# A change to a kernel

A Trainium2 kernel in raw Bass. Each change is traced through the code before it is run; then its result is given, and at the end why.

## The inputs

From the reference program:

~~~python
D_MODEL = 1024
BATCH = 1
SEQ = 256
DEPTH = 2
DEC_BATCH = 8
DEC_SEQ = 8
PAST_LEN = 2048
PAGE_SIZE = 128
D_RNN = D_MODEL
N_RNN_HEADS = 16
RNN_BLOCK = D_RNN // N_RNN_HEADS
RG_CONV_W = 4
RG_C = 8.0
D_CONV = D_MODEL
CC_CONV_W = 31
D_FF = 2816
N_EXPERTS = 8
TOP_K = 2
D_FF_EXPERT = 1408
N_DENSE = (DEPTH + 1) // 2
N_MOE = DEPTH // 2
D_IN = 2 * D_RNN + 2 * D_CONV + 2 * D_MODEL
EPS = 1e-6
kernel_name = "hybrid_rglru_conformer_adaln_moe_step"
_drawn_inputs = setup_inputs
def setup_inputs(seed: int = 0) -> dict:
    key = jax.random.key(seed)
    ks = iter(jax.random.split(key, 48))
    nrm = lambda shape, s: jax.random.normal(next(ks), shape, jnp.float32) * s
    D = D_MODEL
    u = jax.random.uniform(next(ks), (DEPTH, D_RNN), jnp.float32, 0.9, 0.999)
    a0 = u ** (1.0 / RG_C)
    rg_lambda = jnp.log(a0) - jnp.log1p(-a0)
    return {
        "x_prompt": nrm((BATCH, SEQ, D), 1.0),
        "x_sample": nrm((DEC_BATCH, DEC_SEQ, D), 1.0),
        "c_prompt": nrm((BATCH, D), 1.0),
        "c_sample": nrm((DEC_BATCH, D), 1.0),
        "state_rglru_h": nrm((DEPTH, DEC_BATCH, D_RNN), 0.5),
        "state_rglru_conv": nrm((DEPTH, DEC_BATCH, RG_CONV_W - 1, D_RNN), 1.0),
        "state_cconv": nrm((DEPTH, DEC_BATCH, CC_CONV_W - 1, D_CONV), 0.5),
        "ada_w": nrm((DEPTH, D, 6 * D), 0.5 * D ** -0.5),
        "ada_b": nrm((DEPTH, 6 * D), 0.02),
        "norm1_g": 1.0 + nrm((DEPTH, D), 0.02),
        "norm2_g": 1.0 + nrm((DEPTH, D), 0.02),
        "w_in": nrm((DEPTH, D, D_IN), D ** -0.5),
        "rg_conv_w": nrm((DEPTH, RG_CONV_W, D_RNN), RG_CONV_W ** -0.5),
        "rg_conv_b": nrm((DEPTH, D_RNN), 0.02),
        "rg_wa": nrm((DEPTH, N_RNN_HEADS, RNN_BLOCK, RNN_BLOCK), RNN_BLOCK ** -0.5),
        "rg_ba": nrm((DEPTH, D_RNN), 0.02),
        "rg_wx": nrm((DEPTH, N_RNN_HEADS, RNN_BLOCK, RNN_BLOCK), RNN_BLOCK ** -0.5),
        "rg_bx": nrm((DEPTH, D_RNN), 0.02),
        "rg_lambda": rg_lambda,
        "w_branch_a": nrm((DEPTH, D_RNN, D), D_RNN ** -0.5),
        "cc_dw_w": nrm((DEPTH, CC_CONV_W, D_CONV), CC_CONV_W ** -0.5),
        "cc_dw_b": nrm((DEPTH, D_CONV), 0.02),
        "cc_ln_g": 1.0 + nrm((DEPTH, D_CONV), 0.02),
        "cc_ln_b": nrm((DEPTH, D_CONV), 0.02),
        "w_branch_b": nrm((DEPTH, D_CONV, D), D_CONV ** -0.5),
        "b_branch_b": nrm((DEPTH, D), 0.02),
        "w_out": nrm((DEPTH, D, D), D ** -0.5),
        "ffn_w_gate": nrm((N_DENSE, D, D_FF), D ** -0.5),
        "ffn_w_up": nrm((N_DENSE, D, D_FF), D ** -0.5),
        "ffn_w_down": nrm((N_DENSE, D_FF, D), D_FF ** -0.5),
        "moe_router_w": nrm((N_MOE, D, N_EXPERTS), D ** -0.5),
        "moe_router_b": nrm((N_MOE, N_EXPERTS), 0.01),
        "moe_w_gate": nrm((N_MOE, N_EXPERTS, D, D_FF_EXPERT), D ** -0.5),
        "moe_w_up": nrm((N_MOE, N_EXPERTS, D, D_FF_EXPERT), D ** -0.5),
        "moe_w_down": nrm((N_MOE, N_EXPERTS, D_FF_EXPERT, D), D_FF_EXPERT ** -0.5),
        "final_norm_g": 1.0 + nrm((D,), 0.02),
    }
def setup_inputs(seed=0):
    import zlib
    import numpy as np
    out = dict(_drawn_inputs(seed))
    spreads = {}
    factors = {'rg_ba': 8.0, 'rg_bx': 3.862, 'final_norm_g': 2.953}
    for name, (base, spread) in spreads.items():
        noise = np.random.default_rng([zlib.crc32(name.encode()), seed]).standard_normal(out[name].shape)
        drawn = base * np.exp(spread * noise) if base else spread * noise
        out[name] = __import__('jax').numpy.asarray(drawn.astype(out[name].dtype))
    for name, factor in factors.items():
        out[name] = (out[name] * factor).astype(out[name].dtype)
    return out
~~~

## The kernel

This version passes the check below. Parts that the changes do not touch are left out, as marked.

~~~python
from contextlib import ExitStack
from functools import partial
import concourse.bass as bass
from concourse import mybir
F32 = mybir.dt.float32
F32R = mybir.dt.float32r
BF16 = mybir.dt.bfloat16
I32 = mybir.dt.int32
ALU = mybir.AluOpType
ACT = mybir.ActivationFunctionType
AX = mybir.AxisListType
P = 128
DEPTH = 2
D = 1024
NT = D // P
TP = 256
# ... lines 17 to 24 left out
NE = 8
FE = 1408
NFE = FE // P
# ... lines 28 to 46 left out
LOW_N = [sum(ON_POOL[k] == ON_POOL[c] and not PLAIN[k] for k in range(c + 1)) for c in range(NCHUNK)]
HI_N = [sum(not PLAIN[k] for k in range(c + 1)) for c in range(NCHUNK)]
ADA0_SLOT = (0, 1, 2, 3, 3, 0, 4, 0, 4, 0, 4, 4)
ADA0_AFTER = (0, 0, 0, 0, 4, 4, 5, 6, 7, 8, 9, 11)
ADA0_LANDED = tuple(16 * sum(ADA0_SLOT[u] == ADA0_SLOT[s] for u in range(s + 1)) for s in range(NSLICE))
ADA1_LANDED = tuple(16 * (sum(z == s % 2 for z in ADA0_SLOT) + s // 2 + 1) for s in range(NSLICE))
MCH = 8 * 352
MPER = 12
GW, DW = FE // 4, D // 4
# ... lines 56 to 62 stand in the diff
for _l in range(DEPTH):
    for _name, _w in (("n1g", NT), ("n2g", NT), ("rgw", KR * NT), ("rgb", NT), ("ba", NT), ("bx", NT),
                      ("lam", NT), ("ccw", KC * NT), ("ccb", NT), ("lng", NT), ("lnb", NT), ("bbb", NT),
                      ("adab", 48), ("h0", NT * NB)):
        _COL[_name, _l] = _n
        _n += _w
for _name, _w in (("fg", NT), ("c", NT * NSEQ), ("wr", NT * NE), ("br", NE)):
# ... lines 70 to 74 left out
for _name, _w in (("ident", P), ("tri", P), ("iota", P), ("sel", NSEQ), ("jlt", NE * NE), ("eidx", NE),
                  ("blk", NBLK)):
# ... lines 77 to 83 left out
def build(nc, stream, ada, moe, cols_d, cst_d, wrg_d, x_d, rc_d, cc_d, y_o, h_o, rc_o, cc_o):
    with ExitStack() as ctx:
# ... lines 86 to 88 left out
        def place(name, shape, dt, offset=None):
            size = 2 if dt == BF16 else 4
            for n in shape[1:]:
                size *= n
            if offset is None:
                offset = at[0]
                at[0] += (size + 31) // 32 * 32
            return nc.alloc_sbuf_tensor_at(name, shape, dt, offset=offset)
# ... lines 97 to 104 left out
        small = place("small", [P, 8, DEPTH, NT], F32)
        mod = [place(f"mod{l}", [P, 48, NSEQ], F32) for l in range(DEPTH)]
        assert at[0] - o_csil >= NG * DW * 4
# ... lines 108 to 115 left out
        nbi = place("nbi", [P, 2], I32)
        pick2 = place("pick2", [P, 2 * NSEQ], F32)
        ebi = place("ebi", [P, NBLK + NLAST], I32)
# ... lines 119 to 121 left out
        assert NSEQ * PC <= T
# ... lines 123 to 140 left out
        assert 2 * T * 4 <= 3072 and o_tmp + 3072 + NT * T * 4 <= o_ring
# ... lines 142 to 150 left out
        assert 2 * T * 4 + NT * NB * PC * 4 <= NT * T * 4
        prod = place("prod", [P, 2, NB // 2 * TS, KC], F32)
        assert at[0] <= 229344, at[0]
        h_hi = place("h_hi", [P, NF, T], F32R, o_arena)
        h_lo = place("h_lo", [P, NF, T], F32R, o_arena + NF * T * 4)
        assert o_arena + 2 * NF * T * 4 <= o_a
        NA = 4
        assert NA * 512 == 2 * D and o_arena + 49152 <= o_a
        adas = [[place(f"ada0_{i}", [P, NT, 512], F32, o) for i, o in enumerate(
# ... lines 160 to 164 left out
        o_e = o_arena + 2 * NT * FE * 4
        o_s = o_ring + 4 * NFE * DW * 4
        hn = place("hn", [P, NT, T], F32, o_xn)
        acc = place("acc", [P, NT, T], F32, o_xn)
        route = place("route", [P, 2560], F32, o_xn + 10240)
        gsil = place("gsil", [P, NG, GW], F32, o_xn + 10240)
        hT = place("hT", [P, NG, NFE, GS], F32, o_xn + 10240 + 4224)
        assert o_xn + 10240 + 2 * 4224 <= o_tmp
        hn_tok = place("hn_tok", [P, 3, D], F32, o_tmp)
# ... lines 174 to 186 stand in the diff
        assert o_e + 5120 + 3840 <= 229344 and o_e >= o_v
        picked = place("picked", [P, NG, DW], F32, o_tmp)
        rows_d = nc.dram_tensor("token_rows", (T * 4, DW), F32, kind="Internal").ap()
        y = place("y", [P, NG, DW], F32, o_csil)
        ps = [ctx.enter_context(nc.psum_tensor(f"ps{i}", [P, 512], F32)) for i in range(8)]
        def col(name, l, i):
            n = _COL[name, l] if l is not None else _COL[name]
            return cols[:, bass.ds(n + i, 1)]
# ... lines 195 to 197 left out
        def ct(name, w):
            return cst[:, _CST[name]:_CST[name] + w]
        ident = ct("ident", P)
# ... lines 201 to 265 left out
        acc_zero = sem("acc_zero")
        m_done = sem("m_done")
# ... lines 268 to 270 left out
        rows_ready = sem("rows_ready")
        moe_step = sem("moe_step")
        rows_out = sem("rows_out")
        now_ready = sem("now_ready")
        now_seen = sem("now_seen")
        picked_landed = sem("picked_landed")
        xs_ready = sem("xs_ready")
        gsil_ready = sem("gsil_ready")
        hT_ready = sem("hT_ready")
        y_ready = sem("y_ready")
        wt_ready = sem("wt_ready")
        sc_done = sem("sc_done")
        acc_done = sem("acc_done")
# ... lines 284 to 298 left out
        def split_ready(e, c):
            if PLAIN[c]:
                e.wait_ge(chunk_done, c + 1)
            elif ON_POOL[c]:
# ... lines 303 to 315 left out
        def bank_free(e, c):
# ... lines 317 to 323 left out
            elif j < BB:
                e.wait_ge(evac_done, evac_n(p))
            elif j < WO:
                e.wait_ge(tm_made, NT * l + j - BB + 1)
            elif j < PER_LAYER:
                e.wait_ge(x_upd, 2 * NT * l + j - WO + 1)
            elif j % 2 == 0:
# ... lines 331 to 336 left out
        R_SEL, R_P, R_T, R_W, R_C, R_N, R_BASE = 0, 24, 48, 64, 88, 112, 144
# ... lines 338 to 340 left out
        R_S = 2440
        block = ctx.enter_context(nc.Block())
        @block.sync
        def _(e):
# ... lines 345 to 404 left out
            def fetch_gate(ex):
                for q in range(4):
                    e.dma_start(gbuf[:, q, :, :].rearrange("p k f -> p (k f)"), moe[ex * MPER + 2 * q]
                                ).then_inc(g_landed, 16)
            def fetch_up(ex):
                for q in range(4):
                    e.dma_start(ubuf[:, q, :, :].rearrange("p k f -> p (k f)"), moe[ex * MPER + 2 * q + 1]
                                ).then_inc(u_landed, 16)
            def fetch_down(ex):
                for q in range(4):
                    e.dma_start(dbuf[:, q, :, :].rearrange("p f d -> p (f d)"), moe[ex * MPER + 8 + q]
                                ).then_inc(d_landed, 16)
            e.wait_ge(out_done, DEPTH * STORES)
            e.wait_ge(m_ready, 2 * NT)
            fetch_gate(0)
            e.wait_ge(chunk_done, NCHUNK)
            fetch_down(0)
            e.wait_ge(stat_done, 8)
            fetch_up(0)
            for t, m in enumerate(TT):
                e.wait_ge(hn_part, 2 * t + 2)
# ... lines 426 to 450 stand in the diff
            e.wait_ge(out_done, DEPTH * STORES + 16 * NT)
        @block.gpsimd
        def _(e):
            e.memset(ones[:], 1.0).then_inc(const_ready, 1)
            e.memset(eps[:], EPS).then_inc(const_ready, 1)
            e.memset(csil[:], 0.0).then_inc(const_ready, 1)
            def low(a, b):
                for c in range(a, b):
# ... lines 459 to 462 left out
                    e.tensor_tensor(wlo[:, s, :], raw[:, s, :], whi[:, s, :].bitcast(F32), ALU.subtract
# ... lines 464 to 467 left out
            def product(l, h):
# ... lines 469 to 474 left out
                window = bass.AP(a.tensor, a.offset, [list(a.ap[0]), [PC + TS, NB // 2], [1, TS], [1, KC]])
# ... lines 476 to 502 left out
            e.wait_ge(norm_ready, NT)
            low(4, 9)
            mixer(0, 9)
            c1 = C_LAYER[1]
            e.wait_ge(chunk_done, c1)
            pads()
            e.wait_ge(norm_ready, 3 * NT)
# ... lines 510 to 517 stand in the diff
                e.wait_ge(now_ready, n + 1)
                e.sem_inc(now_seen, 1)
                for g in range(groups):
                    e.indirect_dma_start(out=picked[:, g, :], out_offset=None, in_=rows_d[:, :],
# ... lines 522 to 534 stand in the diff
                e.matmul(out, w[0], x2[0], start=start, stop=False)
                e.matmul(out, w[0], x2[1], start=False, stop=False)
                return e.matmul(out, w[1], x2[0], start=False, stop=stop)
            def wtile(s, u):
                return whi[:, s, u * P:(u + 1) * P], wlo[:, s, u * P:(u + 1) * P]
            def main(a, b, xs, ready=None):
                for c in range(a, b):
# ... lines 542 to 544 left out
                    for k in range(NT):
                        if ready is not None and c == a:
                            e.wait_ge(*ready(k))
# ... lines 548 to 563 left out
            def plain(a, b, buf, ready=None):
                for c in range(a, b):
# ... lines 566 to 568 left out
                    for k in range(NT):
                        if c == a and ready is not None:
                            e.wait_ge(*ready(k))
# ... lines 572 to 608 left out
            def spread_lanes(buf, done, bank):
                e.matmul(ps[bank][:, 0:T], ones[:], buf[:], start=True, stop=True).then_inc(done, 1)
# ... lines 611 to 614 left out
            e.sem_inc(ada_turned, 1)
# ... lines 616 to 623 left out
            for l in range(DEPTH):
# ... lines 625 to 679 left out
                if l == 0:
# ... lines 681 to 701 left out
                    for m in range(NT):
                        for k in range(NF - 4, NF):
# ... lines 704 to 709 left out
                            elif k == NF - 1:
# ... lines 711 to 713 left out
            for t, m in enumerate(TT):
                for k in range(NT):
                    n = _COL["wr"] + k * NE
                    mm = e.matmul(ps[0][0:m, t * NE:(t + 1) * NE], hn[:, k, t * P:t * P + m],
                                  cols[:, n:n + NE], start=k == 0, stop=k == NT - 1)
            mm.then_inc(r_pe, 1)
            for t, m in enumerate(TT):
# ... lines 721 to 726 left out
            for t in range(4):
                for u in range(3 if t == 0 else t):
                    w = ones[:] if t == 0 or u < t - 1 else ct("tri", P)
                    mm = e.matmul(ps[1][:, t * NE:(t + 1) * NE], w, sel[:, u * NE:(u + 1) * NE], start=u == 0,
# ... lines 731 to 733 left out
            for n in range(2):
                for t, m in enumerate(TT):
                    hit = R_HIT + (3 * n + t) * P
                    inn = R_IN + (3 * n + t) * NGRP
                    mm = e.matmul(ps[0][:, 0:NGRP], route[0:m, hit:hit + P], route[0:m, inn:inn + NGRP],
# ... lines 739 to 741 left out
            nbig = e.value_load(nbi[0:1, 0:1], min_val=NE - NLAST, max_val=NBLK)
            e.wait_ge(hn_part, 6)
            e.wait_ge(r_dve, 4)
            for t, m in enumerate(TT):
                for n in range(4):
                    bank, at_ = (2, n * 64) if t == 2 else (3 + 4 * (n // 2), n % 2 * TP + t * P)
                    mm = e.matmul(ps[bank][:, at_:at_ + m], route[0:m, R_V + 3 * n + t:R_V + 3 * n + t + 1].broadcast_to(
# ... lines 749 to 755 stand in the diff
                                      wt[32 * j:32 * j + 32, g, :], start=g == 0, stop=g == groups - 1)
                        if g == groups - 1:
                            mm.then_inc(sc_done, 1)
            def product(buf, g):
                for k in range(NT):
                    for j in range(4):
# ... lines 762 to 803 stand in the diff
            links = [0]
            def link(ins):
                links[0] += 1
                ins.then_inc(act_c, 1)
                e.wait_ge(act_c, links[0])
            def high(c):
                s = c % RING
# ... lines 811 to 816 left out
            def evac(c, out, func, **more):
                e.wait_ge(chunk_done, c + 1)
                e.activation(out, ps[c % RING][:, 0:T], func, **more).then_inc(evac_done, 1)
# ... lines 820 to 829 left out
            def square(n, i):
                if n == 4:
                    e.wait_ge(x_final, i + 1)
                elif n:
# ... lines 834 to 860 left out
            e.sem_inc(row_copied, 1)
            e.sem_inc(mod_copied, 1)
# ... lines 863 to 866 left out
            for l in range(DEPTH):
                link(e.activation(small[:, 0, l, :], cv("lam", l, NT), ACT.Abs))
            for l in range(DEPTH):
                e.activation(small[:, 1, l, :], small[:, 0, l, :], ACT.Exp, scale=-1.0).then_inc(csil_ready, 1)
# ... lines 871 to 875 left out
            for l in range(DEPTH):
# ... lines 877 to 894 left out
                for j in range(GB):
                    if j < XR and j % 2 == 0:
                        gate(j // 2)
                    elif XR <= j < GA:
                        short_in(j - XR)
                    elif j >= GA:
                        evac(b + j, sga[:, j - GA, :], ACT.Sigmoid)
                    high(b + j + RING)
                    if l == 0:
                        if j == 1:
                            ada_copy(NA)
                        elif j == 2:
                            mod_copy(0, NA)
                        elif j == 3:
                            ada_copy(NA + 1)
                        elif j < 28 and j % 4 == 1:
                            mod_copy(0, NA + 1 + (j - 4) // 4)
                        elif j < 28 and j % 4 == 3:
                            ada_copy(NA + 2 + (j - 4) // 4)
                    for i in RG_AT[l].get(j, ()):
                        for w, (buf, name) in enumerate(((ab, "ba"), (bb, "bx"))):
# ... lines 916 to 985 left out
                if l == 0:
# ... lines 987 to 996 left out
                            mod_copy(1, NSLICE + g)
                        if j == 3 and g < 11:
                            ada_copy(NSLICE + 1 + g)
                    mod_copy(1, 2 * NSLICE - 1)
                    for c in range(DN + RING, DN + NF):
                        high(c)
# ... lines 1003 to 1009 stand in the diff
            for t, m in enumerate(TT):
                for h in range(2):
                    e.activation(hn_tok[0:m, t, :].rearrange("p (j k c) -> p k j c", j=4, c=32)[:, 4 * h:4 * h + 4],
                                 ps[2 + 2 * t + h][0:m, :].rearrange("p (k j c) -> p k j c", j=4, c=32), ACT.Copy
                                 ).then_inc(hn_part, 1)
            e.wait_ge(routed, 1)
            nbig = e.value_load(nbi[0:1, 0:1], min_val=NE - NLAST, max_val=NBLK)
            e.wait_ge(r_pe, 5)
            e.activation(row[:, :, TP:T], ps[2][:, 0:4 * 64].rearrange("p (n t) -> p n t", n=4), ACT.Copy
                         ).then_inc(rows_ready, 1)
# ... lines 1020 to 1039 stand in the diff
        def _(e):
            links = [0]
            def link(ins):
                links[0] += 1
                ins.then_inc(dve_c, 1)
                e.wait_ge(dve_c, links[0])
            def low(n, out, hi, src):
                return e.tensor_tensor(out, src, hi.bitcast(F32), ALU.subtract)
# ... lines 1048 to 1099 left out
            def tap(out, src, w, b, k, acc, lag):
                if k == 0:
                    if conv_n[0]:
                        e.wait_ge(conv_step, conv_n[0] - (min(lag, 2) - 1))
                    ins = e.tensor_scalar(acc, src, w, b, ALU.mult, ALU.add)
                else:
                    e.wait_ge(conv_step, conv_n[0] - (lag - 1))
                    ins = e.scalar_tensor_tensor(out=out, in0=src, scalar=w, in1=acc, op0=ALU.mult, op1=ALU.add)
# ... lines 1108 to 1124 left out
            def short_pair(l, p):
# ... lines 1126 to 1135 left out
                e.sem_inc(xc_ready, 1)
# ... lines 1137 to 1150 left out
                e.wait_ge(mod_ready, 4 * l + (1 if b <= 16 else 4))
            def residual(l, k, i, src, last):
                part = samples(tmp[:, i % 2, :])
                e.tensor_tensor(part, samples(src), bc_t(mod[l][:, k + i, 1:]), ALU.mult).then_inc(dve_c, 1)
                links[0] += 1
                e.scalar_tensor_tensor(out=x[:, i, 0:TP], in0=src[:, 0:TP], scalar=mod[l][:, k + i, 0:1],
                                       in1=x[:, i, 0:TP], op0=ALU.mult, op1=ALU.add)
# ... lines 1158 to 1166 stand in the diff
            for q in range(4):
                e.tensor_copy(pick2[32 * q:32 * q + 32, NSEQ * (q % 2):NSEQ * (q % 2 + 1)],
                              cst[32 * q:32 * q + 32, _CST["sel"]:_CST["sel"] + NSEQ]).then_inc(pick2_ready, 1)
            e.wait_ge(csil_ready, 1 + DEPTH)
            lam2 = [small[:, k, :, :].rearrange("p l i -> p (l i)") for k in range(8)]
            link(e.tensor_scalar(lam2[2], lam2[1], 2.0, None, ALU.add))
            link(e.reciprocal(lam2[3], lam2[2]))
# ... lines 1174 to 1181 left out
            for l in range(DEPTH):
                link(e.tensor_scalar(small[:, 7, l, :], cv("lam", l, NT), -1.0, 0.0, ALU.mult, ALU.max))
# ... lines 1184 to 1187 left out
            for l in range(DEPTH):
# ... lines 1189 to 1267 left out
                for p in range(4):
                    pair = v[:, 2 * p:2 * p + 2, :]
                    e.tensor_tensor(pair, pair, ps[4][:, 0:T].unsqueeze(1).broadcast_to([P, 2, T]), ALU.subtract
# ... lines 1271 to 1318 left out
                            e.wait_ge(down_done, i + 1)
                        else:
                            e.wait_ge(chunk_done, DN + NF)
                        residual(l, 40, i, ps[i][:, 0:T], x_upd)
            R = lambda off, n: route[:, off:off + n]
            S3 = lambda ap: ap.rearrange("p (t e) -> p t e", e=NE)
# ... lines 1325 to 1331 stand in the diff
            link(e.tensor_tensor(iota32[:].rearrange("p (q c) -> p q c", c=GS), ct("iota", P)[:, 0:GS].unsqueeze(
                1).broadcast_to([P, 4, GS]), ct("iota", P)[:, 0:GS].unsqueeze(1).broadcast_to([P, 4, GS]), ALU.max))
            link(e.tensor_scalar(segs[:], ct("iota", P)[:, 0:NGRP], float(GS), 1.0, ALU.mult, ALU.add))
            link(e.tensor_scalar(slotid[:], segs[:], pm, None, ALU.add))
            link(e.tensor_tensor(R(R_REL, P), ident, ct("iota", P), ALU.mult))
            link(e.tensor_reduce(lane[:, 0:1], R(R_REL, P), AX.X, ALU.add))
            link(e.tensor_tensor(lane[:, 4:5], lane[:, 0:1], pm, ALU.subtract))
            link(e.tensor_scalar(lane[:, 4:5], lane[:, 4:5], 1.0 / GS, None, ALU.mult))
            link(e.tensor_scalar(lane[:, 0:1], lane[:, 0:1], 4.0, None, ALU.mult))
            for t in (1, 2):
                ins = e.tensor_scalar(lane[:, t:t + 1], lane[:, 0:1], 4.0 * P * t, None, ALU.add)
            link(ins)
            link(e.tensor_scalar(R(R_S, 8), ct("eidx", NE), 1.0, None, ALU.min))
# ... lines 1345 to 1351 left out
            bc3 = lambda ap: ap.unsqueeze(2).broadcast_to([P, 3, NE])
            e.tensor_tensor(S3(pp), S3(pp), bc3(R(R_T, 3)), ALU.subtract).then_inc(r_dve, 1)
# ... lines 1354 to 1357 left out
            pj = S3(pp).unsqueeze(2).broadcast_to([P, 3, NE, NE])
            pe_ = S3(pp).unsqueeze(3).broadcast_to([P, 3, NE, NE])
            g4 = lambda ap: ap.rearrange("p (t e j) -> p t e j", e=NE, j=NE)
            link(e.tensor_tensor(g4(R(R_A, 192)), pj, pe_, ALU.is_gt))
            link(e.tensor_tensor(g4(R(R_B, 192)), pj, pe_, ALU.is_equal))
            before = ct("jlt", NE * NE)
            link(e.tensor_tensor(R(R_B, 192).rearrange("p (t m) -> p t m", t=3),
                                 R(R_B, 192).rearrange("p (t m) -> p t m", t=3),
                                 before.unsqueeze(1).broadcast_to([P, 3, NE * NE]), ALU.mult))
# ... lines 1367 to 1381 left out
            link(e.tensor_scalar(blocks, held, float(CAP), 1.0, ALU.is_gt, ALU.add))
            for n in (2 * CAP, 3 * CAP):
                link(e.scalar_tensor_tensor(out=blocks, in0=held, scalar=float(n), in1=blocks, op0=ALU.is_gt,
                                            op1=ALU.add))
            sq8 = lambda ap: ap.rearrange("p (e j) -> p e j", j=NE)
            by_e = lambda ap: ap.unsqueeze(1).broadcast_to([P, NE, NE])
            row8 = lambda ap: ap.unsqueeze(1).broadcast_to([P, 3, NE])
            small_, nsm, fin, big, cut, move = (R(R_S + 8 * q, 8) for q in range(1, 7))
            nbigf = R(R_S + 56, 1)
            link(e.scalar_tensor_tensor(out=small_, in0=blocks, scalar=-float(CAP), in1=held, op0=ALU.mult, op1=ALU.add))
            link(e.scalar_tensor_tensor(out=small_, in0=small_, scalar=float(NGL * GS - CAP), in1=R(R_S, 8), op0=ALU.is_le,
                                        op1=ALU.mult))
            link(e.tensor_tensor(sq8(R(R_A, 64)), by_e(small_), sq8(before), ALU.mult))
            link(e.tensor_reduce(nsm, sq8(R(R_A, 64)), AX.X, ALU.add))
            link(e.scalar_tensor_tensor(out=fin, in0=nsm, scalar=float(NLAST), in1=small_, op0=ALU.is_lt, op1=ALU.mult))
            link(e.tensor_tensor(big, blocks, fin, ALU.subtract))
            link(e.tensor_tensor(sq8(R(R_A, 64)), by_e(big), sq8(before), ALU.mult))
            e.tensor_reduce(nbigf, big, AX.X, ALU.add)
# ... lines 1400 to 1409 stand in the diff
            link(e.tensor_tensor(rank, rank, row8(cut), ALU.is_ge))
            link(e.tensor_tensor(rank, rank, row8(move), ALU.mult))
            link(e.tensor_tensor(S3(slot), S3(slot), rank, ALU.add))
            link(e.scalar_tensor_tensor(out=slot, in0=slot, scalar=1.0, in1=sel, op0=ALU.add, op1=ALU.mult))
            val = lambda n: R(R_V + 3 * n, 3)
            link(e.tensor_reduce(val(0), S3(slot), AX.X, ALU.max))
            link(e.tensor_reduce(val(1), S3(slot), AX.X, ALU.add))
            link(e.tensor_tensor(val(1), val(1), val(0), ALU.subtract))
            NS = NGRP
            d6 = R(R_D, 6 * NS).rearrange("p (q n) -> p q n", n=NS)
            link(e.tensor_tensor(d6, R(R_V, 6).unsqueeze(2).broadcast_to([P, 6, NS]),
                                 segs[:].unsqueeze(1).broadcast_to([P, 6, NS]), ALU.subtract))
            link(e.tensor_scalar(R(R_IN, 6 * NS), R(R_D, 6 * NS), 0.0, None, ALU.is_ge))
            link(e.scalar_tensor_tensor(out=R(R_IN, 6 * NS), in0=R(R_D, 6 * NS), scalar=float(GS),
                                        in1=R(R_IN, 6 * NS), op0=ALU.is_lt, op1=ALU.mult))
            link(e.tensor_tensor(R(R_X, 6 * NS), R(R_IN, 6 * NS), R(R_D, 6 * NS), ALU.mult))
            link(e.tensor_reduce(R(R_A, 6), R(R_X, 6 * NS).rearrange("p (q n) -> p q n", n=NS), AX.X, ALU.add))
            for q in range(6):
                ins = e.tensor_scalar(R(R_HIT + q * P, P), iota32[:], R(R_A + q, 1), lane[:, q % 3:q % 3 + 1],
# ... lines 1429 to 1438 stand in the diff
            link(e.tensor_reduce(R(R_T, NBLK), be, AX.X, ALU.add))
            link(e.tensor_scalar(R(R_T, NBLK), R(R_T, NBLK), -1.0, None, ALU.add))
            link(e.tensor_copy(ebi[:, 0:NBLK], R(R_T, NBLK)))
            of_last = R(R_REL, NLAST * NE).rearrange("p (i e) -> p i e", e=NE)
            link(e.tensor_tensor(small_, fin, ct("eidx", NE), ALU.mult))
            link(e.tensor_tensor(of_last, nsm.unsqueeze(1).broadcast_to([P, NLAST, NE]),
                                 ct("iota", P)[:, 0:NLAST].unsqueeze(2).broadcast_to([P, NLAST, NE]), ALU.is_equal))
            link(e.tensor_tensor(of_last, of_last, small_.unsqueeze(1).broadcast_to([P, NLAST, NE]), ALU.mult))
            link(e.tensor_reduce(R(R_T, NLAST), of_last, AX.X, ALU.add))
# ... lines 1448 to 1453 stand in the diff
                link(e.tensor_tensor(R(R_A, 24), R(R_A, 24), R(R_W, 24), ALU.mult))
                link(e.tensor_reduce(val(2 + n), S3(R(R_A, 24)), AX.X, ALU.add))
            e.sem_inc(r_dve, 1)
            def tokens(landed, groups):
                e.wait_ge(picked_landed, landed)
                for g in range(groups):
                    e.transpose(xg[:, g, :, :].rearrange("p k s -> p (k s)"), picked[:, g, :]).then_inc(xs_ready, 1)
            def follow(seen, at_, groups):
                e.wait_ge(xs_ready, seen)
                e.tensor_copy(now[:, 0:groups], source[:, bass.ds(at_, groups)]).then_inc(now_ready, 1)
            tokens(48, NG)
# ... lines 1465 to 1471 stand in the diff
                    number = slotid[:, bass.ds(at_ + g, 1)]
                    e.scalar_tensor_tensor(out=wt[:, g, :], in0=row[:, 0, :], scalar=number, in1=row[:, 2, :],
                                           op0=ALU.is_equal, op1=ALU.mult).then_inc(moe_step, 1)
                    e.scalar_tensor_tensor(out=part[:], in0=row[:, 1, :], scalar=number, in1=row[:, 3, :],
                                           op0=ALU.is_equal, op1=ALU.mult).then_inc(moe_step, 1)
                e.wait_ge(moe_step, step + 2 * groups)
                for g, part in enumerate((std, rstd, mean)[:groups]):
                    ins = e.tensor_tensor(wt[:, g, :], wt[:, g, :], part[:], ALU.add)
                ins.then_inc(wt_ready, 1)
            def turned(g):
                for j in range(4):
                    for r in range(4):
                        f, q = divmod(NFE * j + r, 4)
                        n = (NFE - 1 - r) // 4 + 1
# ... lines 1486 to 1521 stand in the diff
def kernel(**a):
    import numpy as np
    import concourse.bacc as bacc
    from concourse.bass_utils import run_bass_kernel_spmd
    a = {k: np.asarray(v) for k, v in a.items()}
    def tiles(w):
# ... lines 1528 to 1547 left out
    for x in range(NE):
# ... lines 1549 to 1560 left out
    pk.append(a["moe_router_w"][0].reshape(NT, P, NE).transpose(1, 0, 2).reshape(P, -1))
    pk.append(np.broadcast_to(a["moe_router_b"], (P, NE)))
# ... lines 1563 to 1567 left out
    e8 = np.arange(NE)
    rep = lambda r: np.broadcast_to(np.asarray(r, np.float32).reshape(1, -1), (P, np.size(r)))
    cst = np.concatenate([np.eye(P, dtype=np.float32), (f[:, None] < f[None, :]).astype(np.float32), rep(f), sel,
                          rep(e8[None, :] < e8[:, None]), rep(e8), rep(P * np.arange(NBLK))], 1)
    wrg = np.zeros((DEPTH, P, 2, NT, P), np.float32)
    for w, n in enumerate(("rg_wa", "rg_wx")):
# ... lines 1574 to 1583 left out
    ins = [nc.dram_tensor("in_" + k, v.shape, F32, kind="ExternalInput").ap() for k, v in arrays.items()]
    shapes = dict(y=(P, NT, T), h=(DEPTH, P, NT, NSEQ), rc=(DEPTH, P, NT, NSEQ, PR), cc=(DEPTH, P, NT, NSEQ, PC))
    outs = [nc.dram_tensor("out_" + k, s, F32, kind="ExternalOutput").ap() for k, s in shapes.items()]
# ... lines 1587 to 1594 left out
~~~

## The check

Each version is built for the chip and then run in the instruction-level simulator with its race detector on. The run must end, and the outputs must be finite and agree with the reference within bounds. A version can fail by a data race, a semaphore race, a deadlock, NaN or inf, wrong values, a read of memory that it has not written, or a refusal by the build. The simulator fills memory that was never written with NaN and refuses most reads of bytes that still belong to an earlier tile.

## Change 1, to the kernel above

~~~diff
--- before.py
+++ after.py
@@ -56,7 +56,14 @@
 CAP, NG, GS = 96, 3, 32
 NBLK = 14
 NLAST, NGL = 3, 2
-NGRP = NBLK * NG + NLAST * NGL
+NGRP = NLAST * NGL + NBLK * NG
+HEAD = (("big", 0), ("small", 0), ("big", 1), ("big", 2), ("small", 1), ("big", 3))
+BIGS = sum(kind == "big" for kind, _ in HEAD)
+WIDTH = {"big": NG, "small": NGL}
+HEAD_G = [sum(WIDTH[kind] for kind, _ in HEAD[:n]) for n in range(len(HEAD) + 1)]
+HEAD_SRC = [i * NGL if kind == "small" else NLAST * NGL + i * NG for kind, i in HEAD]
+OFF_N, OFF_G = len(HEAD) - BIGS, HEAD_G[-1] - NG * BIGS
+assert NE - NLAST > BIGS and HEAD[0] == ("big", 0) and HEAD[-1][0] == "big"
 TT = (128, 128, 64)
 _COL = {}
 _n = 0
@@ -174,13 +181,13 @@
         assert o_tmp + 3 * D * 4 <= o_ring
         xg = place("xg", [P, NG, NT, GS], F32, o_s)
         slotid = place("slotid", [P, NGRP], F32, o_s + 3072)
-        blk96 = place("blk96", [P, NBLK], F32, o_s + 3072 + 192)
-        source = place("source", [P, NGRP], I32, o_s + 3072 + 256)
-        now = place("now", [P, NG], I32, o_s + 3072 + 448)
-        lane = place("lane", [P, 8], F32, o_s + 3072 + 480)
+        blk96 = place("blk96", [P, NBLK], F32, o_e + 5120 + 3840 + 704)
+        source = place("source", [P, NGRP + NG], I32, o_s + 3072 + 256)
+        now = place("now", [P, NG], I32, o_s + 3072 + 224)
+        lane = place("lane", [P, 8], F32, o_s + 3072 + 192)
         iota32 = place("iota32", [P, P], F32, o_e + 5120 + 3840)
         segs = place("segs", [P, NGRP], F32, o_e + 5120 + 3840 + 512)
-        assert o_e + 5120 + 3840 + 704 <= 229344
+        assert o_e + 5120 + 3840 + 704 + 64 <= 229344
         assert o_s + 3072 + 512 <= o_arena
         row = place("row", [P, 4, T], F32, o_e)
         wt = place("wt", [P, NG, T], F32, o_e + 5120)
@@ -426,25 +433,23 @@
                 e.dma_start(rows_d[t * 4 * P:(t * P + m) * 4, :].rearrange("(p j) d -> p (j d)", j=4), hn_tok[0:m, t, :]
                             ).then_inc(rows_out, 16)
             e.wait_ge(routed, 1)
+            def fetch(at_, done):
+                ex = e.value_load(ebi[0:1, at_], min_val=0, max_val=NE - 1)
+                e.wait_ge(m_done, done[0])
+                fetch_gate(ex)
+                e.wait_ge(m_done, done[1])
+                fetch_up(ex)
+                e.wait_ge(m_done, done[2])
+                fetch_down(ex)
+            for n in range(1, len(HEAD)):
+                kind, i = HEAD[n]
+                at_ = i if kind == "big" else NBLK + i
+                past, made = WIDTH[HEAD[n - 1][0]], 3 * HEAD_G[n]
+                fetch(slice(at_, at_ + 1), (made - 2 * past, made - past, made))
             nbig = e.value_load(nbi[0:1, 0:1], min_val=NE - NLAST, max_val=NBLK)
-            with e.Fori(1, nbig) as b:
-                ex = e.value_load(ebi[0:1, bass.ds(b, 1)], min_val=0, max_val=NE - 1)
-                e.wait_ge(m_done, b * 9 - 6)
-                fetch_gate(ex)
-                e.wait_ge(m_done, b * 9 - 3)
-                fetch_up(ex)
-                e.wait_ge(m_done, b * 9)
-                fetch_down(ex)
-            past = e.value_load(nbi[0:1, 1:2], min_val=NE - NLAST - 1, max_val=NBLK - 1)
-            for i in range(NLAST):
-                ex = e.value_load(ebi[0:1, NBLK + i:NBLK + i + 1], min_val=0, max_val=NE - 1)
-                free = (3, 6, 9) if i == 0 else (9 + 6 * i - 4, 9 + 6 * i - 2, 9 + 6 * i)
-                e.wait_ge(m_done, past * 9 + free[0])
-                fetch_gate(ex)
-                e.wait_ge(m_done, past * 9 + free[1])
-                fetch_up(ex)
-                e.wait_ge(m_done, past * 9 + free[2])
-                fetch_down(ex)
+            with e.Fori(BIGS, nbig) as b:
+                fetch(bass.ds(b, 1), [b * 9 + (3 * OFF_G - 3 * q) for q in (2, 1, 0)])
+            fetch(slice(NBLK + NLAST - 1, NBLK + NLAST), [nbig * 9 + (3 * OFF_G - 3 * q) for q in (2, 1, 0)])
             for i in range(NT):
                 e.wait_ge(y_out, i + 1)
                 e.dma_start(y_o[:, i, :], acc[:, i, :]).then_inc(out_done, 16)
@@ -510,8 +515,6 @@
             low(c1 + 4, c1 + 10)
             mixer(1, 10)
             e.wait_ge(m_ready, 2 * NT)
-            e.memset(y[:], 0.0).then_inc(acc_zero, 1)
-            e.memset(wt[:], 0.0).then_inc(acc_zero, 1)
             e.wait_ge(r_pe, 2)
             e.memset(acc[:], 0.0).then_inc(acc_zero, 1)
             def pick(n, groups):
@@ -522,13 +525,13 @@
                                          in_offset=bass.IndirectOffsetOnAxis(ap=now[:, g:g + 1], axis=0)
                                          ).then_inc(picked_landed, 16)
             e.wait_ge(rows_out, 48)
-            pick(0, NG)
+            for n, (kind, _) in enumerate(HEAD):
+                pick(n, WIDTH[kind])
             e.wait_ge(routed, 1)
             nbig = e.value_load(nbi[0:1, 0:1], min_val=NE - NLAST, max_val=NBLK)
-            with e.Fori(0, nbig) as b:
-                pick(b + 1, NG)
-            for i in range(1, NLAST):
-                pick(nbig + i, NGL)
+            with e.Fori(BIGS, nbig) as b:
+                pick(b + OFF_N, NG)
+            pick(nbig + OFF_N, NG)
         @block.tensor
         def _(e):
             def split_mm(out, w, x2, start, stop):
@@ -749,7 +752,8 @@
                         [m, P]), ident[0:m, 0:m], start=True, stop=True)
             mm.then_inc(r_pe, 1)
             def scatter(n, h, groups):
-                e.wait_ge(acc_done, n * 8 + 4 * (h + 2))
+                if not (h == 0 and isinstance(n, int) and n == 1):
+                    e.wait_ge(acc_done, n * 8 + (4 * h - 8))
                 for g in range(groups):
                     for j in range(4):
                         mm = e.matmul(ps[4 + j][:, 0:T], y[32 * j:32 * j + 32, g, h * P:(h + 1) * P],
@@ -762,42 +766,44 @@
                         mm = e.matmul(ps[g][32 * j:32 * j + 32, 0:GW], xg[:, g, k, :], buf[:, j, k, :],
                                       start=k == 0, stop=k == NT - 1)
                 mm.then_inc(m_done, 1)
-            def expert(n, tokens, groups, done, before, ready):
+            def expert(n, before, groups, past):
                 e.wait_ge(g_landed, n * 64 + 64)
                 for g in range(groups):
-                    e.wait_ge(y_ready, before + (g + 1))
-                    e.wait_ge(xs_ready, tokens)
+                    if past:
+                        e.wait_ge(y_ready, before + (min(g + 1, past) - past))
+                    elif g == 2:
+                        e.wait_ge(rows_ready, 1)
+                    e.wait_ge(xs_ready, before + (g + 1))
                     product(gbuf, g)
-                    if g < 2:
-                        if g == 0:
-                            e.wait_ge(y_ready, before + ready)
-                            e.wait_ge(wt_ready, n + 1)
-                        scatter(n, g, ready)
+                    if past and g == 0:
+                        e.wait_ge(y_ready, before)
+                        e.wait_ge(wt_ready, n)
+                        scatter(n, 0, past)
                 e.wait_ge(u_landed, n * 64 + 64)
                 for g in range(groups):
-                    e.wait_ge(gsil_ready, done + (g + 1))
+                    e.wait_ge(gsil_ready, before + (g + 1))
                     product(ubuf, g)
+                if past:
+                    scatter(n, 1, past)
                 e.wait_ge(d_landed, n * 64 + 64)
                 for g in range(groups):
-                    e.wait_ge(hT_ready, done + (g + 4))
+                    e.wait_ge(hT_ready, before + (g + 1))
                     for f in range(NFE):
                         for j in range(4):
                             mm = e.matmul(ps[g][32 * j:32 * j + 32, 0:DW], hT[:, g, f, :], dbuf[:, j, f, :],
                                           start=f == 0, stop=f == NFE - 1)
                     mm.then_inc(m_done, 1)
-            e.wait_ge(rows_ready, 3)
-            e.wait_ge(acc_zero, 2)
-            with e.Fori(0, nbig) as b:
-                expert(b, b * 3 + 3, NG, b * 3, b * 3, NG)
-            expert(nbig, nbig * 3 + 3, NGL, nbig * 3, nbig * 3, NG)
-            for i in range(1, NLAST):
-                expert(nbig + i, nbig * 3 + (3 + 2 * i), NGL, nbig * 3 + 2 * i, nbig * 3 + (1 + 2 * i), NGL)
-            end = nbig + NLAST
-            e.wait_ge(y_ready, nbig * 3 + (3 + 2 * NLAST))
-            e.wait_ge(wt_ready, end + 1)
+            for n, (kind, _) in enumerate(HEAD):
+                expert(n, HEAD_G[n], WIDTH[kind], WIDTH[HEAD[n - 1][0]] if n else 0)
+            with e.Fori(BIGS, nbig) as b:
+                expert(b + OFF_N, b * 3 + OFF_G, NG, NG)
+            expert(nbig + OFF_N, nbig * 3 + OFF_G, NGL, NG)
+            end = nbig + (OFF_N + 1)
+            e.wait_ge(y_ready, nbig * 3 + (OFF_G + NGL))
+            e.wait_ge(wt_ready, end)
             scatter(end, 0, NGL)
             scatter(end, 1, NGL)
-            e.wait_ge(acc_done, end * 8 + 16)
+            e.wait_ge(acc_done, end * 8)
             norm(4)
         @block.scalar
         def _(e):
@@ -1003,7 +1009,6 @@
                     load_sqrt()
                     for m in range(1, NT):
                         square(2, m - 1)
-            e.sem_inc(y_ready, NG)
             e.wait_ge(r_dve, 1)
             e.activation(route[:, R_P:R_P + 24], route[:, R_P:R_P + 24], ACT.Exp).then_inc(r_act, 1)
             e.wait_ge(r_pe, 2)
@@ -1020,20 +1025,23 @@
             for h in range(2):
                 e.activation(row[:, 2 * h:2 * h + 2, 0:TP], ps[3 + 4 * h][:].rearrange("p (n t) -> p n t", n=2),
                              ACT.Copy).then_inc(rows_ready, 1)
-            def expert(n, groups, made, before):
+            def expert(n, before, made, groups, past):
                 for g in range(groups):
                     e.wait_ge(m_done, made + (g + 1))
-                    e.wait_ge(hT_ready, before + (g + 1))
+                    if past:
+                        e.wait_ge(hT_ready, before + (min(g + 1, past) - past))
                     e.activation(gsil[:, g, :], ps[g][:, 0:GW], ACT.Silu).then_inc(gsil_ready, 1)
-                e.wait_ge(sc_done, n * 8 + 8)
+                if past:
+                    e.wait_ge(sc_done, n * 8)
                 for g in range(groups):
                     e.wait_ge(m_done, made + (2 * groups + g + 1))
                     e.activation(y[:, g, :], ps[g][:, 0:DW], ACT.Copy).then_inc(y_ready, 1)
-            with e.Fori(0, nbig) as b:
-                expert(b, NG, b * 9, b * 3)
-            expert(nbig, NGL, nbig * 9, nbig * 3)
-            for i in range(1, NLAST):
-                expert(nbig + i, NGL, nbig * 9 + 6 * i, nbig * 3 + (1 + 2 * i))
+            for n, (kind, _) in enumerate(HEAD):
+                expert(n, HEAD_G[n], 3 * HEAD_G[n], WIDTH[kind], WIDTH[HEAD[n - 1][0]] if n else 0)
+            with e.Fori(BIGS, nbig) as b:
+                expert(b + OFF_N, b * 3 + OFF_G, b * 9 + 3 * OFF_G, NG, NG)
+            expert(nbig + OFF_N, nbig * 3 + OFF_G, nbig * 9 + 3 * OFF_G, NGL, NG)
+            e.wait_ge(wt_ready, nbig + (OFF_N + 1))
             load_sqrt()
             norm_std(4)
         @block.vector
@@ -1158,9 +1166,6 @@
                 e.wait_ge(dve_c, links[0])
                 e.tensor_tensor(samples(x[:, i, :]), samples(x[:, i, :]), part, ALU.add
                                 ).then_inc(last, 1)
-            e.sem_inc(acc_done, NT)
-            e.sem_inc(hT_ready, NG)
-            e.sem_inc(wt_ready, 1)
             e.memset(pick2[:], 0.0).then_inc(pick2_ready, 1)
             e.wait_ge(x_in, 48)
             e.wait_ge(pick2_ready, 1)
@@ -1325,7 +1330,7 @@
             bias = cv("br", None, NE).unsqueeze(1).broadcast_to([P, 3, NE])
             pm = R(R_V + 12, 1)
             rest = R(R_REL, GS)
-            link(e.tensor_scalar(blk96[:], ct("blk", NBLK), CAP / P, None, ALU.mult))
+            link(e.tensor_scalar(blk96[:], ct("blk", NBLK), CAP / P, float(NLAST * NGL * GS), ALU.mult, ALU.add))
             link(e.tensor_reduce(rest, ident.rearrange("p (q c) -> p c q", c=GS), AX.X, ALU.add))
             link(e.tensor_tensor(rest, rest, ct("iota", P)[:, 0:GS], ALU.mult))
             link(e.tensor_reduce(pm, rest, AX.X, ALU.add))
@@ -1400,10 +1405,9 @@
             e.tensor_scalar(cut, big, float(CAP), None, ALU.mult)
             link(e.tensor_reduce(R(R_BASE, 8), sq8(R(R_A, 64)), AX.X, ALU.add))
             e.tensor_tensor(move, R(R_BASE, 8), big, ALU.add)
-            link(e.tensor_scalar(R(R_BASE, 8), R(R_BASE, 8), float(CAP), None, ALU.mult))
-            link(e.tensor_scalar(move, move, nbigf, -float(CAP), ALU.subtract, ALU.mult))
+            link(e.tensor_scalar(R(R_BASE, 8), R(R_BASE, 8), float(CAP), float(NLAST * NGL * GS), ALU.mult, ALU.add))
+            link(e.tensor_scalar(move, move, -float(CAP), -float(NLAST * NGL * GS), ALU.mult, ALU.add))
             link(e.scalar_tensor_tensor(out=move, in0=nsm, scalar=float(NGL * GS), in1=move, op0=ALU.mult, op1=ALU.add))
-            link(e.tensor_tensor(move, move, fin, ALU.mult))
             slot = R(R_C, 24)
             rank = S3(R(R_N + 8, 24))
             e.tensor_tensor(S3(slot), rank, row8(R(R_BASE, 8)), ALU.add)
@@ -1429,10 +1433,9 @@
                                       ALU.is_equal, ALU.mult)
             ins.then_inc(r_dve, 1)
             e.wait_ge(r_pe, 4)
-            link(e.tensor_scalar(source[:], ps[0][:, 0:NS], lane[:, 4:5], None, ALU.add))
-            e.tensor_copy(now[:], source[:, 0:NG]).then_inc(now_ready, 1)
-            e.tensor_copy(nbi[:, 0:1], nbigf)
-            link(e.tensor_scalar(nbi[:, 1:2], nbigf, -1.0, None, ALU.add))
+            link(e.tensor_scalar(source[:, 0:NS], ps[0][:, 0:NS], lane[:, 4:5], None, ALU.add))
+            e.tensor_copy(now[:], source[:, HEAD_SRC[0]:HEAD_SRC[0] + NG]).then_inc(now_ready, 1)
+            link(e.tensor_copy(nbi[:, 0:1], nbigf))
             be = R(R_REL, NBLK * NE).rearrange("p (b e) -> p b e", e=NE)
             link(e.tensor_tensor(be, R(R_BASE, 8).unsqueeze(1).broadcast_to([P, NBLK, NE]),
                                  blk96[:].unsqueeze(2).broadcast_to([P, NBLK, NE]), ALU.is_le))
@@ -1448,6 +1451,8 @@
             link(e.tensor_copy(ebi[:, NBLK:NBLK + NLAST], R(R_T, NLAST)))
             e.sem_inc(routed, 1)
             nbig = e.value_load(nbi[0:1, 0:1], min_val=NE - NLAST, max_val=NBLK)
+            S_END = NLAST * NGL
+            link(e.tensor_copy(source[:, bass.ds(nbig * 3 + S_END, NG)], source[:, S_END - NGL:S_END - NGL + NG]))
             for n in range(2):
                 link(e.tensor_tensor(S3(R(R_A, 24)), S3(slot), val(n).unsqueeze(2).broadcast_to([P, 3, NE]),
                                      ALU.is_equal))
@@ -1465,7 +1470,7 @@
             def add(n, h):
                 for j in range(4):
                     i = 2 * j + h
-                    e.wait_ge(sc_done, n * 8 + (4 * h + j + 1))
+                    e.wait_ge(sc_done, n * 8 + (4 * h + j - 7))
                     e.tensor_tensor(acc[:, i, :], acc[:, i, :], ps[4 + j][:, 0:T], ALU.add).then_inc(acc_done, 1)
             def weights(at_, groups, step):
                 for g, part in enumerate((std, rstd, mean)[:groups]):
@@ -1486,36 +1491,36 @@
                         blocks_ = gsil[32 * j:32 * j + 32, g, :].rearrange("p (i c) -> p i c", c=GS)[:, r:NFE:4, :]
                         ins = e.transpose(hT[32 * q:32 * q + 32, g, f:f + n, :], blocks_)
                 ins.then_inc(hT_ready, 1)
-            def hidden(groups, made, done, step):
+            def hidden(groups, made, done):
                 for g in range(groups):
                     e.wait_ge(m_done, made + (groups + g + 1))
                     e.wait_ge(gsil_ready, done + (g + 1))
                     e.tensor_tensor(gsil[:, g, :], gsil[:, g, :], ps[g][:, 0:GW], ALU.mult).then_inc(moe_step, 1)
-                    e.wait_ge(moe_step, step + (2 * groups + g + 1))
+                    e.wait_ge(moe_step, made + (g + 1))
                     turned(g)
-            e.wait_ge(acc_zero, 3)
+            def expert(n, before, made, groups, src, past, more):
+                if more:
+                    follow(before + groups, *more)
+                if past:
+                    add(n, 0)
+                hidden(groups, made, before)
+                if more:
+                    tokens(before * 16 + 16 * (groups + more[1]), more[1])
+                if past:
+                    add(n, 1)
+                weights(src, groups, made + groups)
+            e.wait_ge(acc_zero, 1)
             e.wait_ge(rows_ready, 3)
-            with e.Fori(0, nbig) as b:
-                follow(b * 3 + 3, b * 3 + 3, NG)
-                add(b, 0)
-                add(b, 1)
-                weights(b * 3, NG, b * 9)
-                hidden(NG, b * 9, b * 3, b * 9)
-                tokens(b * 48 + 96, NG)
-            for i in range(NLAST):
-                n = nbig + i
-                if i < NLAST - 1:
-                    follow(nbig * 3 + (3 + 2 * i), nbig * 3 + 2 * (i + 1), NGL)
-                add(n, 0)
-                add(n, 1)
-                weights(nbig * 3 + 2 * i, NGL, nbig * 9 + 6 * i)
-                hidden(NGL, nbig * 9 + 6 * i, nbig * 3 + 2 * i, nbig * 9 + 6 * i)
-                if i < NLAST - 1:
-                    tokens(nbig * 48 + (48 + 32 * (i + 1)), NGL)
-            end = nbig + NLAST
+            for n, (kind, _) in enumerate(HEAD):
+                more = (HEAD_SRC[n + 1], WIDTH[HEAD[n + 1][0]]) if n + 1 < len(HEAD) else (S_END + BIGS * NG, NG)
+                expert(n, HEAD_G[n], 3 * HEAD_G[n], WIDTH[kind], HEAD_SRC[n], WIDTH[HEAD[n - 1][0]] if n else 0, more)
+            with e.Fori(BIGS, nbig) as b:
+                expert(b + OFF_N, b * 3 + OFF_G, b * 9 + 3 * OFF_G, NG, b * 3 + S_END, NG, (b * 3 + (S_END + NG), NG))
+            expert(nbig + OFF_N, nbig * 3 + OFF_G, nbig * 9 + 3 * OFF_G, NGL, S_END - NGL, NG, None)
+            end = nbig + (OFF_N + 1)
             add(end, 0)
             add(end, 1)
-            e.wait_ge(acc_done, end * 8 + 16)
+            e.wait_ge(acc_done, end * 8)
             for i in range(NT):
                 residual(1, 40, i, acc[:, i, :], x_final)
             norm(4, False)
~~~

### Trace

1. Hunks in diff order.
- Constants: `NGRP` stays 48. New are `HEAD`, `BIGS`, `WIDTH`, `HEAD_G`, `HEAD_SRC`, `OFF_N`, `OFF_G`.
- Placement: `blk96`, `now` and `lane` move, and `source` grows to 51 columns.
- Sync: `fetch` for blocks 1 to 5, a loop, and one last block, on `m_done`.
- Pool: memsets of `y` and `wt` go. Picks follow `HEAD`, and the last pick has 3 groups.
- PE: `scatter` and `expert` are renumbered. Waits on `rows_ready` 3 and `acc_zero` 2 go.
- ACT: the `y_ready` preload goes, `expert` is renumbered, and a `wt_ready` wait is added.
- DVE: three preloads go. Slot numbering puts small blocks first, `source` gets a tail copy, and `expert` is reordered.

2. Constants. The widths are 3,2,3,3,2,3, so `HEAD_G` = [0,3,5,8,11,13,16]. `HEAD_SRC` = [6,0,9,12,2,15], `BIGS` = 4, `OFF_N` = 2, `OFF_G` = 4. The assert 5 > 4 holds. Loop block `b` is number b+2 and starts at group 3b+4; b=4 gives 6 and 16, as `HEAD_G[6]` says.

3. Placement. From o_s+3072: `slotid` takes 0..192, `lane` 192..224, `now` 224..236, `source` 256..460, under 512. `segs` ends at +704 after `iota32`, and `blk96` takes 704..760 within 64. The absolute value of `o_e` rests on left-out lines, so the assert against 229344 cannot be summed. `blk96` is written by DVE beside `iota32` and `segs`, in the same phase. No overlap is visible.

4. Slot arithmetic. Small slots must be 0..191 and big ones 192 up. `R_BASE` becomes 96·base+192. `move` was read from the unscaled base, then becomes −96(base+big)−192+64·nsm. Adding gives rank−96·big+64·nsm, which is right. Is dropping the multiply by `fin` safe? Without `fin`, cut is 96·blocks, at least the expert's held count, so no selected rank reaches it. An unselected entry is cleared by `in1=sel, op0=ALU.add, op1=ALU.mult`. `blk96` = 96b+192 agrees with the shifted base in `is_le`. Expert 0 stays out of `small_` because `R_S` is min(eidx,1), so the preloaded block 0 really is expert 0.

5. `source`. Columns 0..47 are written from `ps[0]`. The tail copy reads columns 4..6 and writes 3·nbig+6 .. +3; nbig=5 gives 21..23, nbig=14 gives 48..50, inside 51. It is linked before any `follow`. Head follows read at most 18..20, below 21. Loop b=nbig−1 reads 3b+9 = 3·nbig+6, exactly the copy. Its third group holds a valid row id (big 0's first), so the unused gather stays in bounds. `slotid` at b=13, g=2 is column 47 of 48.

6. Picks. `now_ready` is 1 after the first copy and rises once per `follow`. Pick n waits n+1. Picks total 6+(nbig−4)+1 = nbig+3, and follows total nbig+2, plus the first. `tokens` waits: block 0 waits 16·(3+2)=80, and picks 0 and 1 have issued 5 DMAs. At b=4 the wait is 16·16+96=352=16·22, with 16+3+3 groups issued. Each wait equals everything issued so far, so no partial count meets it. `follow` writes `now` only after the earlier gather landed and its transposes raised `xs_ready`, covering `picked` and `now`.

7. Sync. Block 1: made=9, waits 3,6,9. Block 2: past=2, made=15, waits 11,13,15; block 1 ran 9..15 with gate done at 11 and up at 13. Loop b=4 starts at 48 and waits 42,45,48; block 5 ran 39..48 with gate done at 42. The last block follows a big one and has the same form. Weights are never overwritten early.

8. Semaphores without preloads. `y_ready` for block 2 (before=5, past=2) gives 4,5,5. The y of block 1 ends at 5, and `ps[2]` was evacuated at 3. `wt_ready` ≥ n means blocks 0..n−1 have weighted. `add(1,0)` waits `sc_done` 1..4 and `add(1,1)` 5..8. `scatter(1,1)` waits `acc_done` 4; `scatter(2,0)` waits 8. `moe_step`: `hidden` waits made+g+1, `weights` waits made+3·groups, matching its order after `hidden`. Final `y_ready` is 3nbig+6 and `acc_done` 8(nbig+3), both produced.

9. Could the new order deadlock? In block n, DVE does follow, `add(n,0)`, hidden, tokens, `add(n,1)`, weights. `scatter(n,0)` needs `wt_ready` n from the previous block. The up products need `u_landed` and `gsil_ready`. `scatter(n,1)` needs `add(n,0)`, already earlier on DVE. The down products need `hT_ready` from hidden, before `add(n,1)`. ACT waits `sc_done` 8n before y, after all its gsil writes. No cycle exists. The last block has no follow and closes likewise.

10. Removed PE wait on `rows_ready` 3. Does PE overwrite banks still being read? `ps[2]` in block 0 is guarded by `elif g == 2: e.wait_ge(rows_ready, 1)`, the copy of `ps[2]`. `ps[0]` and `ps[1]` were read by DVE before the transposes that raise `xs_ready`. `ps[7]` is read by the last row copy and first rewritten in `scatter(1,0)`, whose own `acc_done` wait is skipped. That call waits `y_ready` 3, from ACT instructions behind the row copies in a queue which the Trainium skill's PSUM page calls strict FIFO. `ps[4]` to `ps[6]` were covered by `hn_part` 6. Closed.

11. Removed memsets. Block 0 does not scatter. Later scatters read only `past` groups of `y` and `wt`, written in full by the y copies and `weights`. `acc` is still cleared, its increment is now the only `acc_zero`, and DVE waits for 1. `y` lies over older buffers, but its first write follows DVE's `hT_ready` through PE, after the layer work.

12. Reuse inside the loop. `route` lies under `gsil` and `hT`. ACT's first `gsil` write follows `m_done` 1, which follows `xs_ready` 1, raised after DVE's last `route` read; PE's reads are earlier in its queue. `xg` is rewritten after `hidden` waited for all up products. `wt` is rewritten after `add(n,1)` saw `sc_done` 8n, and `y` after the same count. `gsil` waits the previous `hT_ready`. The `hT` write waits for an up product, and the Trainium skill's TensorE page has matmuls completing in program order, so the former down reads are finished.

13. Operands. Expressions such as `before * 16` on b·3+4 resemble the earlier `n * 64` on `nbig + i`, and negative offsets existed in `b * 9 - 6`. The int32 copy carries small row ids exactly. Registers hold a few more loaded indices on SP, and nothing printed shows a limit reached.

14. Weighing. No count, slot or bank fails on the printed lines. The riskiest new access is `scatter(1,0)` writing `ps[7]` with no `acc_done` wait; it closes by `e.wait_ge(y_ready, before)`. What stays open is the unseen value of `o_e` and how the builder bounds `slotid` with an index that fits exactly. The forecast is a pass.

Verdict before the run: it passes the check (chance of passing: 84 in 100).

### Result

The version passed the check. It also gave the right result on a Trainium2 chip.

## Why change 1 passed

A near version failed with a data race:

~~~text
RaceCondition: Single-core race (core 0)
WRITE(std_60) without proper synchronization with prior op READ(std_60) which is DVE instruction #1854, but this WRITE is only synchronized with DVE instructions through #1845.
Prior Instruction I-15705 : DVE TensorTensor wait:S[moe_step]>=R[DVE_tmp_15702] out=[dt.float32@wt_118_set:[[960, 128], [1, 320]]] in=[dt.float32@wt_118_set:[[960, 128], [1, 320]], dt.float32@std_60_set:[[320, 128], [1, 320]]] op=AluOpType.add 
Current Instruction I-12367 : ACT Activation out=[dt.float32@std_60_set+319:[[320, 128], [1, 1]]] in=[dt.float32@eps_53_set:[[1, 128], [1, 1]], 0, 1, 0] func=ActivationFunctionType.Sqrt 
~~~

From that version to this one:

~~~diff
--- before.py
+++ after.py
@@ -1042,4 +1042,5 @@
                 expert(b + OFF_N, b * 3 + OFF_G, b * 9 + 3 * OFF_G, NG, NG)
             expert(nbig + OFF_N, nbig * 3 + OFF_G, nbig * 9 + 3 * OFF_G, NGL, NG)
+            e.wait_ge(wt_ready, nbig + (OFF_N + 1))
             load_sqrt()
             norm_std(4)
~~~

The place most likely to break is the end of the MoE phase, where `std` has two users. In `weights`, DVE borrows `std` as `part` for group 0 and reads it in `e.tensor_tensor(wt[:, g, :], wt[:, g, :], part[:], ALU.add)`. ACT then writes `std` for the final norm.

The old order ran `weights` before `hidden`, so ACT's wait for the down products, which need `hT_ready`, also covered that read. The new `expert` puts `weights` last. After the last y copy, ACT is ordered only behind `hidden`, not behind `add(n, 1)` and `weights`.

The line `e.wait_ge(wt_ready, nbig + (OFF_N + 1))` closes the gap. `wt_ready` rises once per block: 6 + (nbig−4) + 1 = nbig+3, which is exactly the awaited value. The last block's increment sits on its `rstd` add, behind the `std` add in DVE's in-order queue.

The near version lacks only this wait. Its message names DVE I-15705, reading `std_60` into `wt_118`, against ACT Sqrt I-12367, writing element 319 of `std_60` (likely from `load_sqrt()`), with DVE synchronised through #1845 while the read is #1854. The deciding rule, that a cross-engine write after read needs a semaphore, comes from the message and agrees with the skill page on independent engines.

The trace in hindsight. The recounted slots, `source` columns, `m_done`, `picked_landed`, `acc_done` and `wt_ready` values hold, and steps 4 to 12 close real risks. The trace missed the deciding one: step 1 only lists "a `wt_ready` wait is added", step 12 covers `xg`, `wt`, `y`, `gsil` and `hT` but not `std`, and step 14 names `ps[7]` as the riskiest access. The build settles the unsummed `o_e` limit of step 3 and the `slotid` bound of step 14. Steps 3 and 13 rested partly on left-out lines or unseen limits.

To carry over. When a change moves a scratch-reading step later on one engine, list every borrowed buffer and check that the next engine to write it waits on a semaphore raised after that read, especially where the loop hands over to the following phase.
